# A change to a kernel

A Trainium2 kernel in raw Bass. Each change is traced through the code before it is run; then its result is given, and at the end why.

## The inputs

From the reference program:

~~~python
D_MODEL = 1024
BATCH = 1
SEQ = 1024
DEPTH = 2
N_META = 16
CONV_CH = 512
CONV_K = 31
ATT_HEADS = 8
HEAD_DIM = 64
ATT_WIDTH = ATT_HEADS * HEAD_DIM
IDX_HEADS = 8
IDX_DIM = 64
TOPK_MAX = 256
Q_BLOCK = 128
ROPE_THETA = 10000.0
AB_SPLIT_WIDTHS = (CONV_CH, CONV_CH, ATT_WIDTH, ATT_WIDTH, ATT_WIDTH, IDX_HEADS * IDX_DIM, IDX_DIM, IDX_HEADS)
RNN_WIDTH = 1280
RNN_BLOCKS = 10
RNN_BLOCK_W = RNN_WIDTH // RNN_BLOCKS
RNN_CONV_K = 4
RG_C = 8.0
N_GROUPS = 4
EXPERTS_PER_GROUP = 8
N_EXPERTS = N_GROUPS * EXPERTS_PER_GROUP
TOP_K_INNER = 2
D_EXPERT = 512
EXPERT_BLOCK = 128
LN_EPS = 1e-5
DN_ALPHA = (2 * DEPTH) ** 0.25
DN_BETA = (8 * DEPTH) ** -0.25
N_EVEN = (DEPTH + 1) // 2
N_ODD = DEPTH // 2
kernel_name = 'hybrid_conv_dsa_rglru_hmoe'
~~~

The reference program's inputs, by name, type and shape:

~~~text
x: float32 [1, 1024, 1024]
meta_tokens: float32 [16, 1024]
ab_w_in: float32 [1, 1024, 3144]
ab_conv_w: float32 [1, 31, 512]
ab_conv_b: float32 [1, 512]
ab_ln_g: float32 [1, 512]
ab_ln_b: float32 [1, 512]
ab_w_out: float32 [1, 1024, 1024]
c_w_in: float32 [1, 1024, 2560]
c_conv_w: float32 [1, 4, 1280]
c_conv_b: float32 [1, 1280]
c_gate_a_w: float32 [1, 10, 128, 128]
c_gate_a_b: float32 [1, 1280]
c_gate_x_w: float32 [1, 10, 128, 128]
c_gate_x_b: float32 [1, 1280]
c_lambda: float32 [1, 1280]
c_w_out: float32 [1, 1280, 1024]
moe_router_group_w: float32 [2, 1024, 4]
moe_router_group_b: float32 [2, 4]
moe_router_expert_w: float32 [2, 1024, 32]
moe_router_expert_b: float32 [2, 32]
moe_w_gate: float32 [2, 32, 1024, 512]
moe_w_up: float32 [2, 32, 1024, 512]
moe_w_down: float32 [2, 32, 512, 1024]
ln_mix_g: float32 [2, 1024]
ln_mix_b: float32 [2, 1024]
ln_ffn_g: float32 [2, 1024]
ln_ffn_b: float32 [2, 1024]
~~~

## The kernel

This version passes the check below. Parts that the changes do not touch are left out, as marked.

~~~python
from contextlib import ExitStack
import numpy as np
import concourse.bass as bass
from concourse import mybir
ALU = mybir.AluOpType
ACT = mybir.ActivationFunctionType
F32 = mybir.dt.float32
F32R = mybir.dt.float32r
BF16 = mybir.dt.bfloat16
I32 = mybir.dt.int32
U32 = mybir.dt.uint32
X = mybir.AxisListType.X
P = 128
# ... lines 14 to 17 left out
T = META + SEQ
TP = 1044
TC = TP // 3
NB = 1 + SEQ // P
CONV_CH, CONV_K = 512, 31
CT = CONV_CH // P
HEADS, HD = 8, 64
TOPK = 256
RNN = 1280
RT = RNN // P
# ... lines 28 to 30 left out
MAXB = -(-(2 * T + NE * (P - 1)) // P)
ALPHA = float(4 ** 0.25)
EPS = 1e-5
# ... lines 34 to 37 left out
ROT_PAIRS = PAIRS - GLU_PAIRS
# ... lines 39 to 42 left out
PH = 4
NPH, TPH = T // PH, TP // PH
SHIFTS = -(-(CONV_K + PH - 1) // PH)
CG = CONV_CH * PH // P
GC = P // PH
# ... lines 48 to 52 left out
C_PAIR = C_META + 1
C_PHASE = C_PAIR + 4 * NB
# ... lines 55 to 62 left out
def mm3(pe, out, stat, mov, start, stop):
    pe.matmul(out, stat[0], mov[0], start=start, stop=False)
    pe.matmul(out, stat[0], mov[1], start=False, stop=False)
    return pe.matmul(out, stat[1], mov[0], start=False, stop=stop)
class Chain:
    def __init__(self, eng, sem, base=0):
        self.eng, self.sem, self.base, self.n = eng, sem, base, 0
# ... lines 70 to 73 left out
class Ctx:
# ... lines 75 to 80 left out
        done = self.stack.__exit__(*a)
# ... lines 82 to 85 left out
    def sb(self, name, shape, dtype=F32):
        return self.stack.enter_context(self.nc.sbuf_tensor(name, shape, dtype))
    def ps(self, name, shape):
        return self.stack.enter_context(self.nc.psum_tensor(name, shape, F32))
    def sem(self, name):
        self.sems.append(self.nc.alloc_semaphore(name))
        return self.sems[-1]
    def block(self):
        return self.stack.enter_context(self.nc.Block())
# ... lines 95 to 98 left out
        raw = c.sb(name + "_w_raw", [P, 2, KC * P])
# ... lines 100 to 103 left out
        ps = [c.ps(name + f"_ps{s}", [P, 3, 512]) for s in range(2)]
        w_loaded = [c.sem(name + f"_w_loaded{s}") for s in range(2)]
        hi_done = [c.sem(name + f"_hi{s}") for s in range(2)]
# ... lines 107 to 109 left out
        used, stored = c.sem(name + "_used"), c.sem(name + "_stored")
        chain = c.sem(name + "_chain")
        n_pairs, n_stored = loops[-1][1], loops[0][1]
        block = c.block()
# ... lines 114 to 143 left out
            def take(kind, p, s):
                act.wait_ge(mm_done[s], p + 1)
                act.wait_ge(used, p + 1)
                act_step(act, kind, stage, ps[s], s, p).then_inc(taken[s], 1)
# ... lines 148 to 189 left out
            def _(pool):
                lows_and_steps(pool)
            @block.vector
            def _(dve):
                beside(dve)
        else:
            @block.vector
            def _(dve):
                lows_and_steps(dve)
        @block.tensor
        def _(pe):
            with pe.Fori(0, n_pairs) as p:
                for s in range(2):
                    pe.wait_ge(lo_done[s], p + 1)
                    pe.wait_ge(taken[s], p + 1)
                    for j in range(3):
                        for k in range(KC):
                            a, m = slice(k * P, (k + 1) * P), slice(j * TC, (j + 1) * TC)
                            last = mm3(pe, ps[s][:, j, 0:TC], (w_hi[:, s, a], w_lo[:, s, a]),
                                       (hT_hi[:, k, m], hT_lo[:, k, m]), k == 0, k == KC - 1)
                    last.then_inc(mm_done[s], 1)
def rotary_pairs(nc, name, hT_hi, hT_lo, w_pairs_d, pair0, loops, cs, rot_d, rot0, glu=None, **kw):
# ... lines 212 to 233 left out
def index_projections(nc, hT_d, h_raw, hT_hi, hT_lo, w_d, cs, cos_d, sin_d, small, logits, rot_d, stage):
    TILES = [(p, s) for p in range(INDEX_PAIRS) for s in range(2)]
    with Ctx(nc) as c:
        raw = c.sb("qki_w_raw", [P, 2, KC * P])
        w_hi, w_lo = c.sb("qki_w_hi", [P, 2, KC * P], F32R), c.sb("qki_w_lo", [P, 2, KC * P], F32R)
        u, ro = c.sb("qki_u", [P, 2, TP]), c.sb("qki_ro", [P, 2, 2, TP])
        ps = [c.ps(f"qki_ps{s}", [P, 3, 512]) for s in range(2)]
        h_loaded = [c.sem(f"h_loaded{s}") for s in range(RAW)]
        w_loaded = [c.sem(f"qki_w_loaded{s}") for s in range(2)]
        h_hi_done, h_lo_done, w_hi_done, w_lo_done, tile_mm, taken, turned, stored, cs_loaded, small_loaded, zeroed, chain = (
            c.sem("qki_" + n) for n in ("h_hi", "h_lo", "w_hi", "w_lo", "mm", "taken", "turned", "stored", "cs", "small", "zeroed", "chain"))
        block = c.block()
# ... lines 246 to 278 left out
        def _(act):
# ... lines 280 to 287 left out
            def take(n):
                p, s = TILES[n]
                act.wait_ge(tile_mm, n + 1)
                if p:
                    act.wait_ge(turned, p)
                act.activation(stage[:, s, :].rearrange("p (j n) -> p j n", j=3), ps[s][:, :, 0:TC], ACT.Copy).then_inc(taken, 1)
# ... lines 294 to 363 left out
AT = [sum(WIDTH[:b]) for b in range(NB + 1)]
# ... lines 365 to 370 left out
def index_scores(nc, const, rot_d, w_rows, score):
    with Ctx(nc) as c:
# ... lines 373 to 375 left out
        ps = [c.ps(f"ix_ps{s}", [P, 3 * 512]) for s in range(2)]
        wi_ps, wi_mm = c.ps("wi_ps", [P, 512]), c.sem("wi_mm")
        k_loaded, hi_done, hi_copied, lo_done = (c.sem(n) for n in ("ki_loaded", "ix_hi", "ix_copied", "ix_lo"))
        q_loaded = [c.sem(f"qi_loaded{i}") for i in range(HEADS // 2)]
        mm_done, relu_done, add_done, chain = (c.sem(n) for n in ("ix_mm", "ix_relu", "ix_add", "ix_chain"))
        block = c.block()
        raw = ki_lo[:].bitcast(F32)
        @block.sync
        def _(sp):
            for p0 in (0, 64):
                sp.dma_start(raw[p0:p0 + 64, :], head_rows(rot_d, ROT_KI, (1, 1))[:, 0, :]).then_inc(k_loaded, 16)
            for h in range(0, HEADS, 2):
                for p0 in (0, 64):
                    sp.dma_start(qi[p0:p0 + 64, h:h + 2, :].bitcast(F32), head_rows(rot_d, ROT_QI, (h, 2))
                                 ).then_inc(q_loaded[h // 2], 16)
# ... lines 391 to 458 left out
class Keys:
# ... lines 460 to 497 left out
    def count_on_act(self, act, i, step, act_counted, score, junk):
        act.wait_ge(step, i * self.STEPS + (self.BEFORE + 1))
        for b in ON_ACT:
            n = PICKED.index(b)
            at = sum(WIDTH[m] for m in ON_ACT if m < b)
            act.activation(junk[:, at:at + WIDTH[b]], score[:, AT[b]:AT[b] + WIDTH[b]], ACT.Sign, scale=-1.0,
                           bias=self.cand[:, n:n + 1].bitcast(F32), accum_out=self.cnt[:, n:n + 1].bitcast(F32)).then_inc(act_counted, 1)
def project_v(nc, const, hT_hi, hT_lo, wv_d, v, score, keys, glu, glu_d):
    W = HEADS * HD
    with Ctx(nc) as c:
        raw = c.sb("wv_raw", [P, RAW, W])
        hi, lo = c.sb("wv_hi", [P, KC, W], F32R), c.sb("wv_lo", [P, KC, W], F32R)
        junk, junk2, cum_, one_row = (c.sb(n, [P, T]) for n in ("vs_junk", "vs_junk2", "cum", "one_row"))
        ps = [c.ps(f"v_ps{s}", [P, 512]) for s in range(8)]
        hi_done, lo_done, mm_done, v_hi_done, v_lo_done = (c.sem(n) for n in ("wv_hi_done", "wv_lo_done", "v_mm", "v_hi", "v_lo"))
        loaded = [c.sem(f"wv_loaded{s}") for s in range(RAW)]
        chain, glu_out, glu_in = c.sem("vs_chain"), c.sem("glu_out"), c.sem("glu_in")
        block = c.block()
# ... lines 516 to 522 left out
        def _(sp):
            for k in range(KC):
                if k >= RAW:
                    sp.wait_ge(lo_done, k - RAW + 1)
                sp.dma_start(raw[:, k % RAW, :], wv_d[k * P:(k + 1) * P, :]).then_inc(loaded[k % RAW], 16)
            for t in range(CT):
                sp.dma_start(glu_d[P * t:P * (t + 1), :, :], glu[:, t * TP:(t + 1) * TP].rearrange("p (r n) -> p r n", r=PH)
                             ).then_inc(glu_out, 16)
            sp.wait_ge(glu_out, 16 * CT)
            for r in range(PH):
                sp.dma_start(glu[GC * r:GC * (r + 1), :].rearrange("p (g n) -> p g n", g=CG),
                             glu_d.rearrange("(g c) r n -> c g r n", c=GC)[:, :, r, :]).then_inc(glu_in, 16)
            sp.wait_ge(glu_in, 16 * PH)
        @block.gpsimd
        def _(pool):
            for k in range(KC):
                pool.wait_ge(hi_done, k + 1)
                pool.tensor_tensor(lo[:, k, :], raw[:, k % RAW, :], hi[:, k, :].bitcast(F32), ALU.subtract).then_inc(lo_done, 1)
        @block.tensor
        def _(pe):
            for b in range(NB):
                if b >= 8:
                    pe.wait_ge(v_lo_done, 2 * (b - 7))
                m, n = slice(tok0(b), tok0(b) + toks(b)), toks(b)
                for k in range(KC):
                    if b == 0:
                        pe.wait_ge(lo_done, k + 1)
                    last = mm3(pe, ps[b % 8][0:n, :], (hT_hi[:, k, m], hT_lo[:, k, m]), (hi[:, k, :], lo[:, k, :]),
                               k == 0, k == KC - 1)
                last.then_inc(mm_done, 1)
        @block.scalar
        def _(act):
            for k in range(KC):
                act.wait_ge(loaded[k % RAW], 16 * (k // RAW + 1))
                act.activation(hi[:, k, :], raw[:, k % RAW, :], ACT.Copy).then_inc(hi_done, 1)
            act.wait_ge(lo_done, KC)
            for b in range(NB):
                act.wait_ge(mm_done, b + 1)
                for odd in range(2):
                    src, own, _ = halves(b, odd)
                    act.activation(own, src, ACT.Copy).then_inc(v_hi_done, 1)
        @block.vector
        def _(dve):
            ch = Chain(dve, chain)
            def lows(b):
                for odd in range(2):
                    src, own, other = halves(b, odd)
                    dve.wait_ge(v_hi_done, 2 * b + 2)
                    dve.tensor_tensor(other, src, own.bitcast(F32), ALU.subtract).then_inc(v_lo_done, 1)
            def mask(b):
# ... lines 573 to 593 left out
                own = score[0:q, AT[b] + tok0(b):AT[b] + WIDTH[b]]
                ch.link(dve.tensor_tensor(own, own, const[0:q, C_CAUSAL:C_CAUSAL + q], ALU.add))
            ch.link(dve.memset(one_row[:], 1.0))
            for b in range(NB):
                mask(b)
                if b >= 2:
                    lows(b - 2)
# ... lines 601 to 718 stand in the diff
PAIR_END = 2 * NB
GROUP = 4
def key_groups(b):
    return [range(j, min(j + GROUP, b + 1)) for j in range(0, b + 1, GROUP)]
def group_order():
    at, norm_at, k = [], [], 0
    for n in range(N + 1):
        if n < N:
            at.append(k)
            k += len(key_groups(STEPS[n][1]))
        if n and n % PAIR_END == 0:
# ... lines 730 to 738 stand in the diff
        sm, pr = d.sb("sm", [P, 2, T]), d.sb("pr", [P, 2, T])
        pT = d.sb("pT", [P, 2, NB, 2, P], F32R)
        o_low = d.sb("o_low", [P, 2, P])
# ... lines 742 to 767 stand in the diff
        def _(pool):
            def split(h, part):
                s, j = h % 2, part // 2
                hi, lo, rows = ((qs, qs, slice(64, P)), (k_hi, k_lo, slice(0, P)))[j]
                if part == 0:
# ... lines 773 to 775 left out
                if part % 2 == 0:
                    pool.tensor_scalar(hi[:, s, :], raw[:, j, :], 1.0, None, ALU.mult).then_inc(hi_done, 1)
                else:
                    pool.wait_ge(hi_done, 2 * (h - 1) + j + 1)
# ... lines 780 to 790 stand in the diff
                    pe.wait_ge(lo_done, 2 * h + 2)
                if n:
                    pe.wait_ge(s_read, n)
# ... lines 794 to 819 left out
            def denominators(t):
                pe.wait_ge(rden_done, t + 1)
                for k, js in enumerate(key_groups(NB - 1), norm_at[t]):
                    pe.wait_ge(t_free, k - 1)
                    for j in js:
                        a, q = (j % GROUP) * P, toks(j)
                        last = pe.matmul(t_ps[k % 2][:, a:a + q],
# ... lines 827 to 845 stand in the diff
                act.wait_ge(mx_done, n + 1)
                if n >= 2:
                    act.wait_ge(t_mm, at[n - 2] + len(key_groups(STEPS[n - 2][1])))
                act.activation(pr[0:q, n % 2, 0:w], sm[0:q, n % 2, 0:w], ACT.Exp, bias=nmx[0:q, n % 2:n % 2 + 1],
                               scale=HD ** -0.5, accum_out=den[0:q, b, h:h + 1]).then_inc(exp_done, 1)
            def p_high(n):
# ... lines 852 to 854 left out
                for k, js in enumerate(key_groups(STEPS[n][1]), at[n]):
# ... lines 856 to 858 left out
                    act.activation(pT[0:rows, n % 2, js[0]:js[-1] + 1, 0, 0:q], src, ACT.Copy).then_inc(p_hi_done, 1)
            def o_lows(n):
                h, b = STEPS[n]
                own, other = ((slice(0, HD), slice(HD, P)), (slice(HD, P), slice(0, HD)))[h % 2]
                act.wait_ge(pv_mm, n + 1)
# ... lines 864 to 873 stand in the diff
            for n in range(N):
                if n + 1 < N:
                    p_high(n + 1)
# ... lines 877 to 882 stand in the diff
                b = STEPS[n][1]
                q, w = toks(b), WIDTH[b]
                dve.wait_ge(s_mm, n + 1)
                if n >= 2:
                    dve.wait_ge(exp_done, n - 1)
                i = slice(n % 2, n % 2 + 1)
                dve.tensor_tensor_reduce(sm[0:q, n % 2, 0:w], s_ps[0:q, 0:w], score[0:q, AT[b]:AT[b] + w], 1.0,
# ... lines 890 to 892 left out
            def p_low(n):
# ... lines 894 to 896 left out
                for g, (k, js) in enumerate(enumerate(key_groups(STEPS[n][1]), at[n])):
# ... lines 898 to 901 left out
                    dve.tensor_tensor(two[:, :, 1, :], src, two[:, :, 0, :].bitcast(F32), ALU.subtract).then_inc(t_free, 1)
            def take_out(n):
                h, b = STEPS[n]
                own, q = slice((h % 2) * HD, (h % 2 + 1) * HD), toks(b)
                dst = oT[own, h // 2, tok0(b):tok0(b) + q]
# ... lines 907 to 910 left out
            def normalise(t):
                dve.wait_ge(o_done, PAIR_END * (t + 1))
                for k, js in enumerate(key_groups(NB - 1), norm_at[t]):
                    dve.wait_ge(t_mm, k + 1)
                    for j0, j1 in (((0, 1), (1, GROUP)) if js[0] == 0 else ((js[0], js[-1] + 1),)):
                        a, w = tok0(j0), tok0(j1 - 1) + toks(j1 - 1) - tok0(j0)
# ... lines 917 to 922 stand in the diff
            ins.then_inc(ready, 1)
            dve.wait_ge(hi0_done, 1)
            dve.tensor_tensor(qs[64:P, 0, :], raw[64:P, 0, :], qs[64:P, 0, :].bitcast(F32), ALU.subtract).then_inc(lo_done, 1)
            dve.wait_ge(hi0_done, 2)
            dve.tensor_tensor(k_lo[:, 0, :], raw[:, 1, :], k_hi[:, 0, :].bitcast(F32), ALU.subtract).then_inc(lo_done, 1)
# ... lines 928 to 930 left out
            for n in range(N):
# ... lines 932 to 935 left out
                if n % PAIR_END == PAIR_END - 1:
                    t = n // PAIR_END
                    dve.wait_ge(exp_done, n + 1)
                    dve.reciprocal(rden[:, :, 2 * t:2 * t + 2], den[:, :, 2 * t:2 * t + 2]).then_inc(rden_one, 1)
                    dve.wait_ge(rden_one, t + 1)
                    pair = rden[:, :, 2 * t:2 * t + 2].rearrange("p b (a d) -> p b a d", d=1)
                    dve.tensor_copy(rden_rows[:], pair.broadcast_to([P, NB, 2, HD])).then_inc(rden_done, 1)
# ... lines 943 to 948 stand in the diff
    for j in range(2):
        ins = dve.bn_stats(stat[0:q, 6 * j:6 * j + 6], x[0:q, 512 * j:512 * j + 512])
    ch.link(ins)
    ch.link(dve.bn_aggr(stat[0:q, 12:14], stat[0:q, 0:12]))
    dve.tensor_scalar(stat[0:q, 14:15], stat[0:q, 13:14], EPS, None, ALU.add).then_inc(var_done, 1)
    ch.link(dve.scalar_tensor_tensor(x[0:q, :], x[0:q, :], stat[0:q, 12:13], gb[0:q, 0, :], ALU.subtract, ALU.mult))
    dve.wait_ge(root_done, n)
    ch.link(dve.reciprocal(stat[0:q, 14:15], stat[0:q, 15:16]))
    return dve.scalar_tensor_tensor(out[0:q, :], x[0:q, :], stat[0:q, 14:15], gb[0:q, 1, :], ALU.mult, ALU.add)
def layer_norm_root(act, stat, q, var_done, root_done, n):
    act.wait_ge(var_done, n)
    act.activation(stat[0:q, 15:16], stat[0:q, 14:15], ACT.Sqrt).then_inc(root_done, 1)
def mix_out(nc, name, const, srcs, w_d, resid_d, gb_d, wr_d, rb_d, h_d, sum_d, logits, first, scratch=None):
    K = sum(n for _, n, _ in srcs)
    src_tiles, k0 = [], 0
    for arr, n, phased in srcs:
        src_tiles.append((arr, n, slice(k0, k0 + n), phased))
# ... lines 966 to 974 left out
    with Ctx(nc) as c:
        raw = c.sb(name + "_raw", [P, RAW, D])
# ... lines 977 to 987 left out
        w_hi_done, w_lo_done, x_hi_done, x_lo_done, mm, normed, stored, t_mm, t_taken, l_mm, l_done, chain, res_used = (
            c.sem(name + n) for n in ("_whd", "_wld", "_xhd", "_xld", "_mm", "_nd", "_sd", "_tm", "_tt", "_lm", "_ld", "_ch", "_ru"))
        block = c.block()
        blocks, row0 = list(range(first, NB)), tok0(first)
        @block.sync
        def _(sp):
            for k in range(K):
                if k >= RAW:
                    sp.wait_ge(w_lo_done, k - RAW + 1)
                sp.dma_start(raw[:, k % RAW, :], w_d[k * P:(k + 1) * P, :]).then_inc(loaded[k % RAW], 16)
            for j in range(2):
                sp.dma_start(gb[:, j, :], gb_d[j:j + 1, :].broadcast_to([P, D])).then_inc(p_loaded, 16)
            sp.dma_start(wr[:], wr_d).then_inc(p_loaded, 16)
            sp.dma_start(rb[:], rb_d.broadcast_to([P, NG + NE])).then_inc(p_loaded, 16)
            for n, b in enumerate(blocks):
                if n:
                    sp.wait_ge(res_used, n)
                sp.dma_start(res[0:toks(b), :], resid_d[tok0(b):tok0(b) + toks(b), :]).then_inc(r_loaded, 16)
        @block.gpsimd
        def _(pool):
            for n, b in enumerate(blocks):
                pool.wait_ge(normed, n + 1)
                for dst in (h_d, sum_d):
                    pool.dma_start(dst[tok0(b) - row0:tok0(b) - row0 + toks(b), :], h[0:toks(b), :]).then_inc(stored, 16)
            pool.wait_ge(stored, 32 * len(blocks))
        @block.scalar
        def _(act):
# ... lines 1015 to 1022 left out
            for k in range(K):
                act.wait_ge(loaded[k % RAW], 16 * (k // RAW + 1))
                act.activation(w_hi[:, k, :], raw[:, k % RAW, :], ACT.Copy).then_inc(w_hi_done, 1)
            split(1)
            for n, b in enumerate(blocks):
# ... lines 1028 to 1033 left out
                act.activation(hT[:, :, 0:toks(b)], t_ps[:].rearrange("p a (j n) -> p (a j) n", j=4)[:, :, 0:toks(b)],
                               ACT.Copy).then_inc(t_taken, 1)
# ... lines 1036 to 1114 left out
def experts(nc, name, const, logits, h_d, sum_d, wg_d, wu_d, wd_d, first):
    CH = 2048
    NCH = 6
# ... lines 1118 to 1120 left out
    with Ctx(nc) as c:
        raw = c.sb(name + "raw", [P, NCH, CH])
# ... lines 1123 to 1134 left out
        m1, m2, gs, tmp, first_i = (c.sb(name + n, [P, NB, 1]) for n in ("_m1", "_m2", "_gs", "_tm", "_id"))
# ... lines 1136 to 1143 left out
        of_blk, row = c.sb(name + "_ofb", [P, 1]), c.sb(name + "_row", [1, 2 * MAXB + 1])
# ... lines 1145 to 1149 left out
        hi_done = [c.sem(name + f"_hi{i}") for i in range(NCH)]
# ... lines 1151 to 1159 left out
        block = c.block()
# ... lines 1161 to 1427 left out
        def _(pe):
# ... lines 1429 to 1443 left out
            def up(i, g):
                ps = (g_ps, u_ps)[i // 2]
# ... lines 1446 to 1508 left out
SUMS = 4
def combine(nc, name, const, sum_d, gb_d, out_d, hT_hi, hT_lo, first, out0):
# ... lines 1511 to 1513 left out
    with Ctx(nc) as c:
# ... lines 1515 to 1518 left out
        x_loaded, stored = [c.sem(name + f"xl{s}") for s in range(SUMS)], [c.sem(name + f"so{s}") for s in range(SUMS)]
        chain, var_done, root_done, scales, centred, gained, normed, t_mm, hi_d, lo_d = (
            c.sem(name + n) for n in ("ch", "vd", "rtd", "scl", "cen", "gain", "nd", "tm", "hd", "ld"))
        block = c.block()
# ... lines 1523 to 1553 left out
        def _(dve):
# ... lines 1555 to 1564 left out
            def scale(n):
# ... lines 1566 to 1606 left out
        def _(pool):
            pool.wait_ge(gb_loaded, 32)
            for n in range(N):
                pool.wait_ge(gained, n + 1)
                if n >= SUMS:
                    pool.wait_ge(stored[n % SUMS], 16 * (n // SUMS))
                    if turned:
                        pool.wait_ge(t_mm, n - SUMS + 1)
                pool.tensor_tensor(rows(o, n), rows(x, n), gb[0:toks(blocks[n]), 1, :], ALU.add).then_inc(normed, 1)
            pool.wait_ge(normed, N)
        if turned:
            @block.tensor
            def _(pe):
                for n in range(N):
                    q = toks(blocks[n])
                    pe.wait_ge(normed, n + 1)
                    if n >= 2:
                        pe.wait_ge(lo_d, n - 1)
                    for k in range(KC):
                        last = pe.transpose(t_ps[n % 2][:, k // 4, (k % 4) * P:(k % 4) * P + q], rows(o, n)[:, k * P:(k + 1) * P],
                                            const[0:q, C_ID:C_ID + q])
                    last.then_inc(t_mm, 1)
ODD_TILES = [(0, 1)] + [tile for t in range(RT) for tile in ((t + 1, 1), (t, 0)) if tile[0] < RT]
GATE_UNITS = [(j, a0, min(TC, T - a0)) for j in range(2) for a0 in range(0, T, TC)]
def gated_recurrence(nc, hT_hi, hT_lo, w_pairs_d, wab_d, rp, gate):
    B_A, B_X, LAM, CB, CW = 0, RT, 2 * RT, 3 * RT, 4 * RT
    NT, NU = len(ODD_TILES), len(GATE_UNITS)
    with Ctx(nc) as c:
        raw = c.sb("odd_w_raw", [P, 2, KC * P])
# ... lines 1636 to 1640 left out
        ps = [c.ps(f"odd_ps{s}", [P, 3, 512]) for s in range(2)]
        g_ps = [c.ps(f"rg_ps{s}", [P, 512]) for s in range(2)]
        w_loaded = [c.sem(f"odd_w_loaded{s}") for s in range(2)]
        hi_done, lo_done, tile_mm, taken = (c.sem("odd_" + n) for n in ("hi", "lo", "mm", "taken"))
# ... lines 1645 to 1647 left out
        block = c.block()
        @block.sync
        def _(sp):
            for n, (t, s) in enumerate(ODD_TILES):
                if n >= 2:
                    sp.wait_ge(lo_done, n - 1)
                sp.dma_start(raw[:, n % 2, :], w_pairs_d[t, :, s, :]).then_inc(w_loaded[n % 2], 16)
                if n == 1:
                    sp.dma_start(wab[:], wab_d).then_inc(wab_loaded, 16)
# ... lines 1657 to 1687 left out
        def _(act):
# ... lines 1689 to 1693 left out
            def take(n):
                t, s = ODD_TILES[n]
                act.wait_ge(tile_mm, n + 1)
                src = ps[n % 2][:, :, 0:TC]
                if s:
                    if t >= 2:
                        act.wait_ge(conv_d, t - 1)
                    act.activation(xr[:, t % 2, RCONV - 1:].rearrange("p (j n) -> p j n", j=3), src, ACT.Copy).then_inc(taken, 1)
                else:
                    act.activation(gate[:, t, :].rearrange("p (j n) -> p j n", j=3), src, ACT.Gelu_apprx_tanh).then_inc(taken, 1)
# ... lines 1704 to 1730 left out
            act.activation(sp_[:, RT:2 * RT], sp_[:, 0:RT], ACT.Exp, scale=-1.0).then_inc(lam_d, 1)
            act.wait_ge(lam_d, 3)
            act.activation(sp_[:, 0:RT], sp_[:, RT:2 * RT], ACT.Ln, bias=1.0).then_inc(lam_d, 1)
# ... lines 1734 to 1749 left out
        def _(dve):
            ch = Chain(dve, chain)
            def split_lo(n):
                dve.wait_ge(hi_done, n + 1)
# ... lines 1754 to 1797 left out
        def _(pool):
            def gated(t):
                pool.wait_ge(sig_d, NU * (t + 1))
                pool.wait_ge(conv_d, t + 1)
                pool.tensor_tensor(ii[:, t % 2, :], ii[:, t % 2, :], xc[:, t % 2, :], ALU.mult).then_inc(ix_d, 1)
            def out(t):
                pool.wait_ge(h_d, t + 1)
                pool.wait_ge(taken, min(2 * t + 3, NT))
                pool.tensor_tensor(gate[:, t, 0:T], tt[:, t % 2, :], gate[:, t, 0:T], ALU.mult).then_inc(y_d, 1)
            gated(0)
            for t in range(RT):
                if t + 1 < RT:
                    gated(t + 1)
                out(t)
            pool.wait_ge(y_d, RT)
def trunk(nc, A, out):
    dram = lambda n, s, d=F32: nc.dram_tensor(n, s, d).ap()
    rot_d = dram("rot", (ROT_PAIRS, 4, 2, 32, TP))
    h1_d, h2_d, h3_d = dram("h1", (T, D)), dram("h2", (T, D)), dram("h3", (SEQ, D))
    s1_d, s3_d = dram("sum1", (T, D)), dram("sum3", (SEQ, D))
    glu_d, a_d = dram("glu_rows", (CONV_CH, PH, TPH)), dram("conv_rows", (CONV_CH, PH, NPH))
    with Ctx(nc) as g:
        const = g.sb("const", [P, C_ALL])
        cb, lnp, rp = g.sb("conv_b", [P, CG]), g.sb("lnp", [P, 2 * CG]), g.sb("rp", [P, 8 * RT])
        logits = g.sb("logits", [P, NB, NG + NE])
        with Ctx(nc) as c:
            glu, v = c.sb("glu", [P, CG * TPH]), c.sb("v_hi_lo", [P, NB, HEADS, 2 * HD], F32R)
            score, keys = c.sb("score", [P, AT[-1]]), Keys(c)
            glu4 = glu[:].rearrange("p (g n) -> p g n", g=CG)
            aT = glu[:, 0:CT * T].rearrange("p (t x) -> p t x", t=CT)
            with Ctx(nc) as d:
                hT_hi, hT_lo = d.sb("hT_hi", [P, KC, TP], F32R), d.sb("hT_lo", [P, KC, TP], F32R)
                with Ctx(nc) as e:
                    cs = e.sb("cos_sin", [P, 2, TP])
                    with Ctx(nc) as f:
                        stage = f.sb("qki_stage", [P, 2, TP])
                        small = [(const, A["const"]), (cb, A["conv_b"]), (lnp, A["conv_ln"]), (rp, A["rg_params"])]
                        index_projections(nc, A["hT"], score[:, 0:RAW * TP].rearrange("p (s n) -> p s n", s=RAW), hT_hi, hT_lo,
                                          A["w_even"], cs, A["cos"], A["sin"], small, logits, rot_d, stage)
                        index_scores(nc, const, rot_d, stage[:, 0, :], score)
                    junk, act_junk = e.sb("key_junk", [P, T]), e.sb("act_junk", [P, sum(WIDTH[b] for b in ON_ACT)], BF16)
                    bit_step, counted, act_counted = e.sem("bit_step"), e.sem("key_counted"), e.sem("act_counted")
                    def search(dve):
                        keys.search(dve, bit_step, counted, act_counted, score, junk)
                    def count(act, p, s):
                        for k in range(BITS_PER_TILE):
                            keys.count_on_act(act, p * 2 * BITS_PER_TILE + s * BITS_PER_TILE + k, bit_step, act_counted, score, act_junk)
                    rotary_pairs(nc, "qkg", hT_hi, hT_lo, A["w_even"], INDEX_PAIRS, [(0, PAIRS - INDEX_PAIRS - GLU_PAIRS),
# ... lines 1846 to 1854 stand in the diff
        with Ctx(nc) as c:
            gate = c.sb("gate", [P, RT, TP])
            with Ctx(nc) as d:
                hT_hi, hT_lo = d.sb("h2T_hi", [P, KC, TP], F32R), d.sb("h2T_lo", [P, KC, TP], F32R)
                with Ctx(nc) as e:
# ... lines 1860 to 1862 left out
                    def _(dve):
                        dve.memset(hT_hi[:, :, T:TP].bitcast(F32), 0.0).then_inc(z, 1)
                        dve.memset(hT_lo[:, :, T:TP].bitcast(F32), 0.0).then_inc(z, 1)
                        dve.wait_ge(z, 2)
                combine(nc, "c0", const, s1_d, A["ln_ffn0"], h2_d, hT_hi, hT_lo, 0, 0)
                gated_recurrence(nc, hT_hi, hT_lo, A["w_odd"], A["w_rg"], rp, gate)
            mix_out(nc, "m1", const, [(gate, RT, False)], A["w_out1"], h2_d, A["ln_mix1"], A["wr1"], A["rb1"],
# ... lines 1870 to 1872 left out
def lay_out(i):
# ... lines 1874 to 1880 left out
    def tile(m):
        return m.reshape(KC, P, P).transpose(1, 0, 2).reshape(P, KC * P)
# ... lines 1883 to 1897 left out
    const = np.zeros((P, C_ALL), np.float32)
# ... lines 1899 to 1915 left out
    band, c, taps = np.zeros((CG, PH, GC, SHIFTS, PH, GC), np.float32), np.arange(GC), f["ab_conv_w"][0]
# ... lines 1917 to 1922 left out
    A = {
# ... lines 1924 to 1949 left out
~~~

## The check

Each version is built for the chip and then run in the instruction-level simulator with its race detector on. The run must end, and the outputs must be finite and agree with the reference within bounds. A version can fail by a data race, a semaphore race, a deadlock, NaN or inf, wrong values, a read of memory that it has not written, or a refusal by the build. The simulator fills memory that was never written with NaN and refuses most reads of bytes that still belong to an earlier tile.

## Change 1, to the kernel above

~~~diff
--- before.py
+++ after.py
@@ -601,118 +601,6 @@
             lows(NB - 2)
             lows(NB - 1)
             dve.wait_ge(v_lo_done, 2 * NB)
-BAND_RING, CONV_BANKS = 3, 4
-def conv_in_phases(nc, const, band_d, glu4, cb, lnp, a_d):
-    PAD = SHIFTS - 1
-    W4 = CG // CT
-    with Ctx(nc) as c:
-        raw = c.sb("band_raw", [P, BAND_RING, SHIFTS * P])
-        b_hi, b_lo = (c.sb(n, [P, BAND_RING, SHIFTS * P], F32R) for n in ("band_hi", "band_lo"))
-        g_hi, g_lo = (c.sb(n, [P, BAND_RING, PAD + NPH], F32R) for n in ("g4_hi", "g4_lo"))
-        sq = c.sb("conv_sq", [P, CG, NPH])
-        mean, std, rstd = (c.sb(n, [P, NPH]) for n in ("conv_mean", "conv_std", "conv_rstd"))
-        ps = [c.ps(f"conv_ps{i}", [P, 512]) for i in range(CONV_BANKS)]
-        mu_ps, var_ps = c.ps("mu_ps", [P, 512]), c.ps("var_ps", [P, 512])
-        band_loaded = [c.sem(f"band_loaded{i}") for i in range(BAND_RING)]
-        g_hi_done, b_hi_done, g_lo_done, b_lo_done, padded, conv_mm, conv_done = (
-            c.sem(n) for n in ("g4_hi_done", "band_hi_done", "g4_lo_done", "band_lo_done", "g4_padded", "conv_mm", "conv_done"))
-        mu_mm, mean_done, cen_done, sq_done, var_mm, eps_done, std_done, rstd_done, normed, swished, stored = (
-            c.sem(n) for n in ("mu_mm", "mean_done", "cen_done", "sq_done", "var_mm", "eps_done", "std_done", "rstd_done",
-                               "conv_normed", "swished", "conv_stored"))
-        block = c.block()
-        @block.sync
-        def _(sp):
-            for g in range(CG):
-                if g >= BAND_RING:
-                    sp.wait_ge(b_lo_done, g - BAND_RING + 1)
-                sp.dma_start(raw[:, g % BAND_RING, :], band_d[g]).then_inc(band_loaded[g % BAND_RING], 16)
-            sp.wait_ge(swished, CG)
-            for r in range(PH):
-                sp.dma_start(a_d.rearrange("(g c) r n -> c g r n", c=GC)[:, :, r, :], glu4[GC * r:GC * (r + 1), :, 0:NPH]
-                             ).then_inc(stored, 16)
-            sp.wait_ge(stored, 16 * PH)
-        @block.gpsimd
-        def _(pool):
-            for g in range(CG):
-                s = g % BAND_RING
-                pool.wait_ge(g_hi_done, g + 1)
-                pool.tensor_tensor(g_lo[:, s, PAD:], glu4[:, g, 0:NPH], g_hi[:, s, PAD:].bitcast(F32), ALU.subtract
-                                   ).then_inc(g_lo_done, 1)
-        @block.tensor
-        def _(pe):
-            phase = const[:, C_PHASE:C_PHASE + P]
-            def mean_of(g):
-                pe.wait_ge(conv_done, g + 1)
-                return pe.matmul(mu_ps[:, 0:NPH], phase, glu4[:, g, 0:NPH], start=g == 0, stop=g == CG - 1)
-            pe.wait_ge(padded, 2)
-            for g in range(CG):
-                s = g % BAND_RING
-                pe.wait_ge(g_lo_done, g + 1)
-                pe.wait_ge(b_lo_done, g + 1)
-                if g >= CONV_BANKS:
-                    pe.wait_ge(conv_done, g - CONV_BANKS + 1)
-                for d in range(SHIFTS):
-                    m, a = slice(d * P, (d + 1) * P), slice(PAD - d, PAD - d + NPH)
-                    last = mm3(pe, ps[g % CONV_BANKS][:, 0:NPH], (b_hi[:, s, m], b_lo[:, s, m]), (g_hi[:, s, a], g_lo[:, s, a]),
-                               d == 0, d == SHIFTS - 1)
-                last.then_inc(conv_mm, 1)
-                if g >= 2:
-                    mean_of(g - 2)
-            mean_of(CG - 2)
-            mean_of(CG - 1).then_inc(mu_mm, 1)
-            for g in range(CG):
-                pe.wait_ge(sq_done, g // W4 + 1)
-                last = pe.matmul(var_ps[:, 0:NPH], phase, sq[:, g, :], start=g == 0, stop=g == CG - 1)
-            last.then_inc(var_mm, 1)
-        @block.scalar
-        def _(act):
-            def take(g):
-                act.wait_ge(conv_mm, g + 1)
-                act.activation(glu4[:, g, 0:NPH], ps[g % CONV_BANKS][:, 0:NPH], ACT.Identity, bias=cb[:, g:g + 1]
-                               ).then_inc(conv_done, 1)
-            for g in range(CG):
-                s = g % BAND_RING
-                if g >= BAND_RING:
-                    act.wait_ge(conv_mm, g - BAND_RING + 1)
-                act.activation(g_hi[:, s, PAD:], glu4[:, g, 0:NPH], ACT.Copy).then_inc(g_hi_done, 1)
-                act.wait_ge(band_loaded[s], 16 * (g // BAND_RING + 1))
-                act.activation(b_hi[:, s, :], raw[:, s, :], ACT.Copy).then_inc(b_hi_done, 1)
-                if g >= 2:
-                    take(g - 2)
-            take(CG - 2)
-            take(CG - 1)
-            act.wait_ge(mu_mm, 1)
-            act.activation(mean[:], mu_ps[:, 0:NPH], ACT.Copy, scale=1.0 / CONV_CH).then_inc(mean_done, 1)
-            for t in range(CT):
-                act.wait_ge(cen_done, t + 1)
-                act.activation(sq[:, W4 * t:W4 * (t + 1), :], glu4[:, W4 * t:W4 * (t + 1), 0:NPH], ACT.Square).then_inc(sq_done, 1)
-            act.wait_ge(eps_done, 1)
-            act.activation(std[:], std[:], ACT.Sqrt).then_inc(std_done, 1)
-            for g in range(CG):
-                act.wait_ge(normed, g // W4 + 1)
-                act.activation(glu4[:, g, 0:NPH], glu4[:, g, 0:NPH], ACT.Silu, bias=lnp[:, CG + g:CG + g + 1],
-                               scale=lnp[:, g:g + 1]).then_inc(swished, 1)
-        @block.vector
-        def _(dve):
-            for part in (g_hi, g_lo):
-                dve.memset(part[:, :, 0:PAD].bitcast(F32), 0.0).then_inc(padded, 1)
-            for g in range(CG):
-                s = g % BAND_RING
-                dve.wait_ge(b_hi_done, g + 1)
-                dve.tensor_tensor(b_lo[:, s, :], raw[:, s, :], b_hi[:, s, :].bitcast(F32), ALU.subtract).then_inc(b_lo_done, 1)
-            tile = lambda t: glu4[:, W4 * t:W4 * (t + 1), 0:NPH]
-            every = lambda row: row[:].rearrange("p (a n) -> p a n", a=1).broadcast_to([P, W4, NPH])
-            dve.wait_ge(mean_done, 1)
-            for t in range(CT):
-                dve.tensor_tensor(tile(t), tile(t), every(mean), ALU.subtract).then_inc(cen_done, 1)
-            dve.wait_ge(var_mm, 1)
-            dve.tensor_scalar(std[:], var_ps[:, 0:NPH], 1.0 / CONV_CH, EPS, ALU.mult, ALU.add).then_inc(eps_done, 1)
-            dve.wait_ge(std_done, 1)
-            dve.reciprocal(rstd[:], std[:]).then_inc(rstd_done, 1)
-            dve.wait_ge(rstd_done, 1)
-            dve.wait_ge(sq_done, CT)
-            for t in range(CT):
-                dve.tensor_tensor(tile(t), tile(t), every(rstd), ALU.mult).then_inc(normed, 1)
 ORDER = (0, 8, 1, 7, 2, 6, 3, 5, 4)
 STEPS = [(h, b) for h in range(HEADS) for b in ORDER]
 N = len(STEPS)
@@ -730,9 +618,17 @@
             norm_at.append(k)
             k += len(key_groups(NB - 1))
     return at, norm_at
-def attention(nc, rot_d, const, v, score, oT, a_d, aT):
+BANDS, BAND_RING = SHIFTS * 3, 2
+FIRST_TAPS, TAPS_A, TAPS_B = 2 * BANDS, 5, 4
+TAPS = CG * BANDS
+CONV_STEPS = -(-(TAPS - FIRST_TAPS) // (TAPS_A + TAPS_B))
+W4 = CG // CT
+BESIDE_PART = {0: 0, 2: 1, 3: 2}
+MEAN_AT, CENTRE_AT, VAR_AT, ROOT_AT, SCALE_AT, SWISH_AT, OUT_AT = (CONV_STEPS + n for n in (1, 4, 6, 11, 13, 15, 17))
+def attention_and_conv(nc, rot_d, const, v, score, oT, band_d, glu4, cb, lnp, a_d, aT):
     at, norm_at = group_order()
     turned_before = [sum(len(key_groups(b)) for _, b in STEPS[:n]) for n in range(N + 1)]
+    PAD = SHIFTS - 1
     with Ctx(nc) as d:
         raw = d.sb("qk_raw", [P, 2, TP])
         qs, k_hi, k_lo = (d.sb(n, [P, 2, TP], F32R) for n in ("q_hi_lo", "k_hi", "k_lo"))
@@ -742,26 +638,57 @@
         mx, nmx = (d.sb(n, [P, 2]) for n in ("mx", "nmx"))
         den, rden = (d.sb(n, [P, NB, HEADS]) for n in ("den", "rden"))
         rden_rows = d.sb("rden_rows", [P, NB, 2, HD])
+        b_raw = d.sb("band_raw", [P, BAND_RING, SHIFTS * P])
+        b_hi, b_lo = (d.sb(n, [P, BAND_RING, SHIFTS * P], F32R) for n in ("band_hi", "band_lo"))
+        g_hi, g_lo = (d.sb(n, [P, BAND_RING, PAD + NPH], F32R) for n in ("g4_hi", "g4_lo"))
+        spare = d.sb("conv_spare", [P, 2, W4, NPH])
+        mean, std, half = d.sb("conv_mean", [P, NPH]), d.sb("conv_std", [P, NPH]), d.sb("conv_half", [P, 2 * CG])
         s_ps = d.ps("s_ps", [P, 3 * 512])
         t_ps = [d.ps(f"t_ps{i}", [P, 512]) for i in range(2)]
         o_ps = [d.ps(f"o_ps{i}", [P, 512]) for i in range(2)]
+        c_ps = d.ps("c_ps", [P, 512])
         loaded, hi0_done, hi_done, lo_done = d.sem("qk_loaded"), d.sem("qk_hi0"), d.sem("qk_hi"), d.sem("qk_lo")
         s_mm, s_read, mx_done, exp_done, t_mm, p_hi_done, t_free, pv_mm, low_done, o_added, o_done, rden_one, rden_done, ready = (
             d.sem(n) for n in ("s_mm", "s_read", "mx_done", "exp_done", "t_mm", "p_hi", "t_free", "pv_mm", "o_low", "o_added",
                                "o_done", "rden_one", "rden_done", "at_ready"))
-        a_loaded = d.sem("a_loaded")
+        band_loaded = [d.sem(f"band_loaded{i}") for i in range(BAND_RING)]
+        g_hi_done, b_hi_done, g_lo_done, b_lo_done, padded, conv_mm, conv_done, a_loaded = (
+            d.sem(n) for n in ("g4_hi_done", "band_hi_done", "g4_lo_done", "band_lo_done", "g4_padded", "conv_mm", "conv_done", "a_loaded"))
+        mu_mm, mean_done, cen_done, sq_done, var_mm, eps_done, std_done, rstd_done, normed, halved, turned_on, lined, swished, stored = (
+            d.sem(n) for n in ("mu_mm", "mean_done", "cen_done", "sq_done", "var_mm", "eps_done", "std_done", "rstd_done", "conv_normed",
+                               "halved", "tanh_done", "lined", "swished", "conv_stored"))
+        def tile(t):
+            return glu4[:, W4 * t:W4 * (t + 1), 0:NPH]
+        def every(row):
+            return row[:].rearrange("p (a n) -> p a n", a=1).broadcast_to([P, W4, NPH])
         block = d.block()
         @block.sync
         def _(sp):
-            for h in range(HEADS):
+            def load_head(h):
                 if h:
                     sp.wait_ge(lo_done, 2 * h)
                 for j, row in enumerate((ROT_Q, ROT_K)):
                     for p0 in (0, 64):
                         sp.dma_start(raw[p0:p0 + 64, j, :], head_rows(rot_d, row, (h, 1))[:, 0, :]).then_inc(loaded, 16)
-                if h == 1:
-                    for t in range(CT):
-                        sp.dma_start(aT[:, t, :], a_d[P * t:P * (t + 1), :, :].rearrange("c r n -> c (r n)")).then_inc(a_loaded, 16)
+            def load_band(g):
+                if g >= BAND_RING:
+                    sp.wait_ge(b_lo_done, g - BAND_RING + 1)
+                sp.dma_start(b_raw[:, g % BAND_RING, :], band_d[g]).then_inc(band_loaded[g % BAND_RING], 16)
+            load_band(0)
+            load_head(0)
+            for g in range(1, 4):
+                load_band(g)
+            for h in range(1, HEADS):
+                load_head(h)
+                for g in range(min(3 * h + 1, CG), min(3 * h + 4, CG)):
+                    load_band(g)
+            sp.wait_ge(swished, CT)
+            for r in range(PH):
+                sp.dma_start(a_d.rearrange("(g c) r n -> c g r n", c=GC)[:, :, r, :], glu4[GC * r:GC * (r + 1), :, 0:NPH]
+                             ).then_inc(stored, 16)
+            sp.wait_ge(stored, 16 * PH)
+            for t in range(CT):
+                sp.dma_start(aT[:, t, :], a_d[P * t:P * (t + 1), :, :].rearrange("c r n -> c (r n)")).then_inc(a_loaded, 16)
             sp.wait_ge(loaded, 64 * HEADS)
             sp.wait_ge(a_loaded, 16 * CT)
         @block.gpsimd
@@ -780,11 +707,64 @@
                     pool.tensor_tensor(lo[rows, s, :], raw[rows, j, :], hi[rows, s, :].bitcast(F32), ALU.subtract
                                        ).then_inc(lo_done, 1)
                     pool.wait_ge(lo_done, 2 * h + j + 1)
+            def lows(g):
+                s = g % BAND_RING
+                pool.wait_ge(g_hi_done, g + 1)
+                pool.tensor_tensor(g_lo[:, s, PAD:], glu4[:, g, 0:NPH], g_hi[:, s, PAD:].bitcast(F32), ALU.subtract
+                                   ).then_inc(g_lo_done, 1)
+                pool.wait_ge(b_hi_done, g + 1)
+                pool.tensor_tensor(b_lo[:, s, :], b_raw[:, s, :], b_hi[:, s, :].bitcast(F32), ALU.subtract).then_inc(b_lo_done, 1)
+            def line(g):
+                pool.wait_ge(turned_on, g + 1)
+                pool.tensor_scalar(glu4[:, g, 0:NPH], glu4[:, g, 0:NPH], half[:, g:g + 1], half[:, CG + g:CG + g + 1], ALU.mult, ALU.add
+                                   ).then_inc(lined, 1)
+            lows(0)
+            lows(1)
+            pool.tensor_scalar(half[:], lnp[:], 0.5, None, ALU.mult).then_inc(halved, 1)
+            pool.wait_ge(b_lo_done, 2)
             for h in range(1, HEADS):
                 for part in range(4):
                     split(h, part)
+                    g = 3 * h - 1 + BESIDE_PART.get(part, CG)
+                    if g < CG:
+                        if part % 2 == 0:
+                            pool.wait_ge(hi_done, 2 * (h - 1) + part // 2 + 1)
+                        lows(g)
+                        pool.wait_ge(b_lo_done, g + 1)
+            pool.wait_ge(halved, 1)
+            for g in range(CG):
+                line(g)
         @block.tensor
         def _(pe):
+            phase = const[:, C_PHASE:C_PHASE + P]
+            def taps(ms):
+                for m in ms:
+                    g, r = divmod(m, BANDS)
+                    k, part = divmod(r, 3)
+                    s = g % BAND_RING
+                    if r == 0:
+                        pe.wait_ge(g_lo_done, g + 1)
+                        pe.wait_ge(b_lo_done, g + 1)
+                        if g:
+                            pe.wait_ge(conv_done, g)
+                    w, a = slice(k * P, (k + 1) * P), slice(PAD - k, PAD - k + NPH)
+                    last = pe.matmul(c_ps[:, 0:NPH], (b_hi, b_hi, b_lo)[part][:, s, w], (g_hi, g_lo, g_hi)[part][:, s, a],
+                                     start=r == 0, stop=r == BANDS - 1)
+                    if r == BANDS - 1:
+                        last.then_inc(conv_mm, 1)
+            def means(gs):
+                pe.wait_ge(conv_done, CG)
+                for g in gs:
+                    last = pe.matmul(c_ps[:, 0:NPH], phase, glu4[:, g, 0:NPH], start=g == 0, stop=g == CG - 1)
+                if g == CG - 1:
+                    last.then_inc(mu_mm, 1)
+            def variances(t):
+                pe.wait_ge(sq_done, t + 1)
+                if t == 0:
+                    pe.wait_ge(mean_done, 1)
+                for i in range(W4):
+                    last = pe.matmul(c_ps[:, 0:NPH], phase, spare[:, t % 2, i, :], start=t == 0 and i == 0, stop=t == CT - 1 and i == W4 - 1)
+                last.then_inc(var_mm, 1)
             def scores(n):
                 h, b = STEPS[n]
                 if n % NB == 0:
@@ -827,19 +807,66 @@
                                          rden_rows[0:q, j, :, :].rearrange("p a d -> p (a d)"),
                                          const[0:q, C_ID:C_ID + q], start=True, stop=True)
                     last.then_inc(t_mm, 1)
+            pe.wait_ge(padded, 2)
+            taps(range(FIRST_TAPS))
             scores(0)
             scores(1)
             turned(0)
             for n in range(N):
+                m = FIRST_TAPS + n * (TAPS_A + TAPS_B)
                 if n + 2 < N:
                     scores(n + 2)
+                taps(range(min(m, TAPS), min(m + TAPS_A, TAPS)))
                 if n + 1 < N:
                     turned(n + 1)
+                taps(range(min(m + TAPS_A, TAPS), min(m + TAPS_A + TAPS_B, TAPS)))
                 values(n)
                 if n % PAIR_END == PAIR_END - 1:
                     denominators(n // PAIR_END)
+                if MEAN_AT <= n < MEAN_AT + 2:
+                    means(range((n - MEAN_AT) * CG // 2, (n + 1 - MEAN_AT) * CG // 2))
+                if VAR_AT <= n < VAR_AT + CT:
+                    variances(n - VAR_AT)
         @block.scalar
         def _(act):
+            def highs(g):
+                s = g % BAND_RING
+                if g >= BAND_RING:
+                    act.wait_ge(conv_mm, g - BAND_RING + 1)
+                act.activation(g_hi[:, s, PAD:], glu4[:, g, 0:NPH], ACT.Copy).then_inc(g_hi_done, 1)
+                act.wait_ge(band_loaded[s], 16 * (g // BAND_RING + 1))
+                act.activation(b_hi[:, s, :], b_raw[:, s, :], ACT.Copy).then_inc(b_hi_done, 1)
+            def take_conv(g):
+                act.wait_ge(conv_mm, g + 1)
+                act.activation(glu4[:, g, 0:NPH], c_ps[:, 0:NPH], ACT.Identity, bias=cb[:, g:g + 1]).then_inc(conv_done, 1)
+            def beside(n):
+                done = lambda n: min(FIRST_TAPS + (n + 1) * (TAPS_A + TAPS_B), TAPS) // BANDS
+                for g in range(done(n - 1), done(n)):
+                    take_conv(g)
+                    if g + BAND_RING < CG:
+                        highs(g + BAND_RING)
+                if n == MEAN_AT + 2:
+                    act.wait_ge(mu_mm, 1)
+                    act.activation(mean[:], c_ps[:, 0:NPH], ACT.Copy, scale=1.0 / CONV_CH).then_inc(mean_done, 1)
+                t = n - CENTRE_AT - 1
+                if 0 <= t < CT:
+                    act.wait_ge(cen_done, t + 1)
+                    if t >= 2:
+                        act.wait_ge(var_mm, t - 1)
+                    act.activation(spare[:, t % 2, :, :], tile(t), ACT.Square).then_inc(sq_done, 1)
+                if n == ROOT_AT:
+                    act.wait_ge(eps_done, 1)
+                    act.activation(std[:], std[:], ACT.Sqrt).then_inc(std_done, 1)
+                t = n - SWISH_AT
+                if 0 <= t < CT:
+                    act.wait_ge(normed, t + 1)
+                    act.wait_ge(halved, 1)
+                    if t >= 2:
+                        act.wait_ge(swished, t - 1)
+                    for i in range(W4):
+                        g = W4 * t + i
+                        act.activation(spare[:, t % 2, i, :], glu4[:, g, 0:NPH], ACT.Tanh, bias=half[:, CG + g:CG + g + 1],
+                                       scale=half[:, g:g + 1]).then_inc(turned_on, 1)
             def exps(n):
                 h, b = STEPS[n]
                 q, w = toks(b), WIDTH[b]
@@ -864,10 +891,15 @@
                 if n >= 2:
                     act.wait_ge(o_done, n - 1)
                 act.activation(o_low[own, n % 2, 0:toks(b)], o_ps[n % 2][other, 0:toks(b)], ACT.Copy).then_inc(low_done, 1)
+            highs(0)
+            highs(1)
             act.wait_ge(loaded, 64)
             act.wait_ge(ready, 1)
             act.activation(qs[:, 0, :], raw[:, 0, :], ACT.Copy).then_inc(hi0_done, 1)
             act.activation(k_hi[:, 0, :], raw[:, 1, :], ACT.Copy).then_inc(hi0_done, 1)
+            for g in range(FIRST_TAPS // BANDS):
+                take_conv(g)
+                highs(g + BAND_RING)
             exps(0)
             exps(1)
             p_high(0)
@@ -877,6 +909,7 @@
                 if n + 2 < N:
                     exps(n + 2)
                 o_lows(n)
+                beside(n)
         @block.vector
         def _(dve):
             def biased(n):
@@ -917,6 +950,27 @@
                         p0 = (j0 % GROUP) * P
                         last = dve.tensor_tensor(oT[:, t, a:a + w], t_ps[k % 2][:, p0:p0 + w], oT[:, t, a:a + w], ALU.mult)
                     last.then_inc(t_free, 1)
+            def beside(n):
+                t = n - CENTRE_AT
+                if 0 <= t < CT:
+                    dve.wait_ge(mean_done, 1)
+                    dve.tensor_tensor(tile(t), tile(t), every(mean), ALU.subtract).then_inc(cen_done, 1)
+                if n == VAR_AT + CT:
+                    dve.wait_ge(var_mm, CT)
+                    dve.tensor_scalar(std[:], c_ps[:, 0:NPH], 1.0 / CONV_CH, EPS, ALU.mult, ALU.add).then_inc(eps_done, 1)
+                if n == SCALE_AT - 1:
+                    dve.wait_ge(std_done, 1)
+                    dve.reciprocal(mean[:], std[:]).then_inc(rstd_done, 1)
+                    dve.wait_ge(rstd_done, 1)
+                t = n - SCALE_AT
+                if 0 <= t < CT:
+                    dve.tensor_tensor(tile(t), tile(t), every(mean), ALU.mult).then_inc(normed, 1)
+                t = n - OUT_AT
+                if 0 <= t < CT:
+                    dve.wait_ge(lined, W4 * (t + 1))
+                    dve.scalar_tensor_tensor(tile(t), spare[:, t % 2, :, :], 1.0, tile(t), ALU.add, ALU.mult).then_inc(swished, 1)
+            for part in (g_hi, g_lo):
+                dve.memset(part[:, :, 0:PAD].bitcast(F32), 0.0).then_inc(padded, 1)
             dve.memset(den[:], 1.0)
             for i in range(2):
                 ins = dve.memset(t_ps[i][:], 0.0)
@@ -943,6 +997,7 @@
                 take_out(n)
                 if n % PAIR_END == PAIR_END - 1:
                     normalise(n // PAIR_END)
+                beside(n)
             dve.wait_ge(t_free, norm_at[-1] + len(key_groups(NB - 1)))
 LN_STEPS = 5
 def layer_norm_rows(dve, ch, x, stat, gb, q, out, var_done, root_done, n):
@@ -1846,9 +1901,8 @@
                                  (PAIRS - INDEX_PAIRS - GLU_PAIRS, PAIRS - INDEX_PAIRS)],
                                  cs, rot_d, ROT_Q, glu, on_pool=True, beside=search, beside_act=count)
                 project_v(nc, const, hT_hi, hT_lo, A["wv"], v, score, keys, glu, glu_d)
-            conv_in_phases(nc, const, A["conv_band"], glu4, cb, lnp, a_d)
             oT = c.sb("oT", [P, 4, T])
-            attention(nc, rot_d, const, v, score, oT, a_d, aT)
+            attention_and_conv(nc, rot_d, const, v, score, oT, A["conv_band"], glu4, cb, lnp, a_d, aT)
             mix_out(nc, "m0", const, [(aT, CT, True), (oT, 4, False)], A["w_out0"],
                     A["h0"], A["ln_mix0"], A["wr0"], A["rb0"], h1_d, s1_d, logits, 0, score[:, 0:3 * D])
         experts(nc, "e0", const, logits, h1_d, s1_d, A["moe_w_gate"][0], A["moe_w_up"][0], A["moe_w_down"][0], 0)
~~~

### Trace

1. The hunks, in order.
 - Hunk 1 deletes `conv_in_phases`: its block, its six PSUM tensors, its ring of 3 and all its semaphores.
 - Hunk 2 adds constants and renames the function `attention_and_conv`. CG=16, SHIFTS=9, NPH=260, N=72 give BANDS=27, TAPS=432, FIRST_TAPS=54, CONV_STEPS=42. MEAN_AT, CENTRE_AT, VAR_AT, ROOT_AT, SCALE_AT, SWISH_AT, OUT_AT = 43, 46, 48, 53, 55, 57, 59.
 - Hunk 3 adds band and g4 rings of 2, `spare`, `mean`, `std`, `half`, bank `c_ps`, semaphores, and SP loads, store and `aT` reload.
 - Hunk 4 gives Pool `lows`, `half` and `line`. PE gets `taps`, `means`, `variances`.
 - Hunk 5 places the PE work in the step loop and defines ACT `highs`, `take_conv`, `beside`.
 - Hunks 6 and 7 call them on ACT; 8 and 9 add the DVE `beside` and pad memsets. Hunk 10 changes the call site.

2. Space. PSUM: `s_ps` 3 banks, `t_ps` 2, `o_ps` 2, `c_ps` 1, exactly 8.
 SBUF per partition, outer: `glu` 16704, `v` 36864, `oT` 16640, `cb`, `lnp`, `rp`, `logits` 64+128+320+1296; with widths 16+128b, `score` is 19008. Sum 91024.
 Attention: raw 8352, q/k 25056, `sm` and `pr` 16640, `pT` 18432, `o_low` 1024, small 592, `rden_rows` 4608. Sum 74704.
 New: 9216+18432+4288+8320+2080+128 = 42464.
 Total 208192 against about 212,800 (the Trainium skill's SBUF page gives about 208 KiB usable). About 4,600 bytes remain for `const` and `Keys`. Their definitions are left out. The printed parts of `const` (identity, causal, 36 pair columns, 128 phase columns) come to about 1.7 KB, so it probably fits; this remains a residual risk.

3. Prologue. Does `taps(range(54))` deadlock before `scores(0)`? Group 0 needs `g_lo_done`, `b_lo_done` ≥ 1, from Pool `lows(0)`, from ACT `highs(0)`, from `load_band(0)`. Group 1 needs `conv_done` ≥ 1. ACT reaches `take_conv(0)` after `loaded` 64, `ready` 1 and two copies, none of which needs PE. `highs(2)` needs `band_loaded[0]` 32; `load_band(2)` waits `b_lo_done` ≥ 1. `highs(3)` needs band 3, which waits `b_lo_done` ≥ 2 from `lows(1)`. All of these advance, so the prologue ends.

4. Ring reuse at two slots. `highs(g)` waits `conv_mm` ≥ g-1, the end of PE's group g-2 in that slot. That group began only after `g_lo_done` and `b_lo_done` g-1, so Pool's reads of both hi slots are finished too. Pool's write of `g_lo` waits `g_hi_done` g+1, which carries the same `conv_mm`. `b_raw` is reloaded after `b_lo_done` g-1, and that subtraction followed ACT's copy through `b_hi_done`. The pads are covered by `pe.wait_ge(padded, 2)`. The slots hold.

5. `glu4` in place: `take_conv(g)` overwrites what `highs(g)` and `lows(g)` read. `conv_mm` g+1 follows `g_lo_done` g+1, which follows both. Closed.

6. One bank for all groups. PE starts group g with `pe.wait_ge(conv_done, g)`, so group g-1 has been copied out. Each group's first matmul has `start=r == 0`; other matmuls in between target other banks, and first_mm clears only its own bank per the Trainium skill's PSUM page. Three products per shift match `mm3`. The group is intact.

7. Loop alignment. Group g≥2 starts at PE step 3(g-2) and ends at 3(g-2)+2. ACT `done`: done(-1)=2, done(0)=2, done(2)=3, done(41)=16; so `take_conv(g)` runs in ACT step 3(g-2)+2, after `o_lows(n)`. PE at n+1 then waits for it; `o_lows(n)` needs no PE work later than `values(n)`. Last trip n=41: m=423, taps 423..431. No group is missed.

8. Can Pool's mix of `split` and `lows` close a cycle? Groups: h=1 gives 2,3,4; h=2 5,6,7; h=3 8,9,10; h=4 11,12,13; h=5 14,15. Part 1 adds 16 or more and is skipped.
 - `lows(4)` waits `highs(4)` at ACT step 2, whose band waits `b_lo_done` 3, from `lows(2)`. PE needs it at step 6.
 - The slot wait inside `split` is left out; the least it needs is that head h-2's scores ended. For h=2 that is `scores(8)`, issued at PE step 6, before `lows(5)`, needed at step 9.
 - h=3: `scores(17)` at step 15, `lows(8)` needed at 18. h=4: step 24, `lows(11)` needed at 27. h=5: step 33, `lows(14)` needed at 36.
 Three steps of slack each time.

9. SP's single queue. Bands 4..6 follow head 1, 7..9 head 2, 10..12 head 3, 13..15 head 4: sixteen in all. Head 3 stands behind band 9, which waits `b_lo_done` 8, from `lows(7)` after ACT step 11; head 3's scores start at PE step 25. Head 5 stands behind band 15, `lows(13)`, ACT step 29; needed by step 43. `highs(7)` at ACT step 11 needs band 7, which waits `lows(5)`, about step 6. `highs(10)` at 20 needs `lows(8)`, about 15. `highs(13)` at 29 needs `lows(11)`, about 24. No cycle. Each slot's `band_loaded` has at most one load in flight.

10. Mean and variance. `means` at PE 43, 44 wait `conv_done` 16 (ACT 41). ACT 45 copies `c_ps` to `mean`. DVE 46..49 centre after `mean_done`. ACT 47..50 square; slot reuse at t=2 waits `var_mm` 1 (PE 48, ACT 49). PE `variances` at 48..51 first waits `mean_done`, so the restart in `c_ps` follows ACT's read. DVE 52 waits `var_mm` 4, ACT 53 takes the root, DVE 54 waits `std_done`. `reciprocal(mean[:], std[:])` overwrites `mean`: the subtractions that read it lie behind `cen_done`, `sq_done`, `var_mm`, which DVE has waited on. `rstd_done` orders the read after.

11. Swish. `half` is 0.5·`lnp`; tanh takes y/2, `line` makes y/2, and `(tanh+1)·(y/2)` equals silu(y). ACT 57+t waits `normed` t+1 (DVE 55+t). `spare` slots 0 and 1 were last read by PE before `var_mm` 4, which leads to `normed`. At t=2, ACT 59 waits `swished` 1 from DVE 59. Does DVE 59 need ACT 59's `beside`? It needs `lined` 4, from tanh at ACT 57, and `take_out(59)` needs `o_lows(59)`, which precedes `beside`. No cycle. Pool reaches `line` after `split(7)`, which needs scores of about step 51, earlier than 57. `line(g)` waits `turned_on` g+1, so ACT's read precedes the overwrite.

12. Output. SP waits `swished` 4, stores `glu4`, waits `stored` 64, then loads `aT`, which aliases `glu`. All Pool, ACT and DVE accesses lie behind `swished` 4; the store's reads lie behind `stored`. `a_loaded` is awaited before the block ends.

13. Operands. Pool touches only SBUF (`half`, `spare`-free `line`, rings). DVE and ACT read fp32 `c_ps`. F32R operands are written as F32R by ACT and Pool, and the pads through the same bitcast memset. Pool's `tensor_scalar` takes two fp32 [P,1] scalars of one dtype; the Trainium skill does not say more about that form on Pool.

14. Forecast: a pass. The riskiest new access is the `aT` load over `glu`, closed by `sp.wait_ge(stored, 16 * PH)` behind `sp.wait_ge(swished, CT)`. What remains is the SBUF total, with about 4,600 bytes for unseen definitions, and the hidden wait in `split`.

Verdict before the run: it passes the check (chance of passing: 85 in 100).

### Result

The version passed the check. It also gave the right result on a Trainium2 chip.

## Why change 1 passed

A near version deadlocked:

~~~text
DeadlockException: Deadlock detected!
simulate(): machine quiescent with 9 timeline(s) still parked — deadlock:
  Core 0: PE waits for PL, PL waits for ACT, ACT waits for PE.
  The program has branches, so an instruction said to be still to come may never run.
  Core 0: PE is stuck at I-3768 (EventSemaphore, just before kernel.py:778): qk_lo (Sem103) is 7 and must be >= 8. PL I-2859 (TensorTensor, kernel.py:709) would add 1, but comes 3 instructions after I-2854, where PL is stuck; 8 more instructions would add to it.
[cut]
~~~

From that version to this one:

~~~diff
--- before.py
+++ after.py
@@ -624,4 +624,5 @@
 CONV_STEPS = -(-(TAPS - FIRST_TAPS) // (TAPS_A + TAPS_B))
 W4 = CG // CT
+BESIDE_PART = {0: 0, 2: 1, 3: 2}
 MEAN_AT, CENTRE_AT, VAR_AT, ROOT_AT, SCALE_AT, SWISH_AT, OUT_AT = (CONV_STEPS + n for n in (1, 4, 6, 11, 13, 15, 17))
 def attention_and_conv(nc, rot_d, const, v, score, oT, band_d, glu4, cb, lnp, a_d, aT):
@@ -676,13 +677,10 @@
             load_band(0)
             load_head(0)
-            load_band(1)
-            load_head(1)
-            for h in range(2, HEADS):
-                for g in range(4 * h - 6, min(4 * h - 2, CG)):
+            for g in range(1, 4):
+                load_band(g)
+            for h in range(1, HEADS):
+                load_head(h)
+                for g in range(min(3 * h + 1, CG), min(3 * h + 4, CG)):
                     load_band(g)
-                if h < 6:
-                    load_head(h)
-            for h in range(6, HEADS):
-                load_head(h)
             sp.wait_ge(swished, CT)
             for r in range(PH):
@@ -728,5 +726,5 @@
                 for part in range(4):
                     split(h, part)
-                    g = 4 * (h - 1) + part + 2
+                    g = 3 * h - 1 + BESIDE_PART.get(part, CG)
                     if g < CG:
                         if part % 2 == 0:
~~~

The place most easily broken is Pool's single in-order queue, where conv `lows(g)` stand between the parts of `split(h, part)`. PE takes head h's first scores at step 9h-2 after `pe.wait_ge(lo_done, 2 * h + 2)`, so no `lows` before part 3 may need conv work that PE issues later.

In the near version `g = 4 * (h - 1) + part + 2` put `lows(12)` after part 2 of head 3. `highs(12)` follows `take_conv(10)` in ACT step 26, and group 10's last taps are in PE step 26. PE was parked at step 25 with `qk_lo` 7 of 8, which is head 3's wait (2·3+2), with only part 3 missing. Pool's stop at I-2854, three instructions before the adding I-2859, is likely `lows(12)`; the message does not name it. `lows(11)` needs only ACT step 23, so it passes. The eight further adders are heads 4 to 7.

`g = 3 * h - 1 + BESIDE_PART.get(part, CG)` leaves at most `lows(3h)` ahead of part 3. It needs ACT step 9h-10, eight steps before 9h-2 (17 against 25 for head 3). Group 3h+1 comes after part 3. The rule comes from the code's queue order and counts, confirmed by the message.

The trace in hindsight. The forecast was right. Steps 8 and 9 decided it, but only in part. Step 8 asked whether `split` can hold up `lows` ("Three steps of slack each time"), and step 9 whether bands hold up head loads on SP. Neither asked whether a `lows` ahead of part 3 holds back `lo_done`, the direction in which the near version deadlocked, though their numbers (head 3 at step 25, `highs(10)` at 20) nearly give it. Step 14 named the `aT` load as riskiest instead. Step 2 rested on the unseen `Keys` and `const` sizes, step 8 on a guess at the hidden wait in `split`, and step 13 left Pool's two-scalar form open. The pass settles the first two for this build, and the run on the chip settles the third for this operand.

To carry over. When side work is interleaved into a queue that also feeds the main loop, check both directions: for each side item placed before a main increment, compare the consumer's step that produces its input with the consumer's step that waits for that increment.
